# A change to a kernel

A Trainium2 kernel in Tile. Each change is traced through the code before it is run; then its result is given, and at the end why.

## The inputs

From the reference program:

~~~python
D_MODEL = 1024
BATCH = 1
SEQ = 1024
DEPTH = 1
D_HY = D_MODEL
HY_ORDER = 2
HY_SHORT_CONV = 3
HY_EMB_DIM = 33
HY_FILTER_HIDDEN = 64
HY_FAST_DECAY_PCT = 0.3
HY_SLOW_DECAY_PCT = 1.5
HY_DECAY_TARGET = 1e-2
HY_FILTER_OUT_STD = 0.01
HY_COLS = (HY_ORDER + 1) * D_HY
SSD_EXPAND = 2
D_SSM = SSD_EXPAND * D_MODEL
SSD_HEADDIM = 64
SSD_HEADS = D_SSM // SSD_HEADDIM
SSD_GROUPS = 8
SSD_STATE = 128
SSD_CONV = 5
SSD_CHUNK = 128
SSD_CONV_DIM = D_SSM + 2 * SSD_GROUPS * SSD_STATE
SSD_DT_MIN = 1e-3
SSD_DT_MAX = 1e-1
SSD_COLS = D_SSM + SSD_CONV_DIM + 2 * SSD_HEADS
N_BRANCH = 2
GATE_COLS = N_BRANCH * D_MODEL
IN_COLS = HY_COLS + SSD_COLS + GATE_COLS
N_EXPERTS = 64
TOP_K = 8
N_EXPERT_GROUPS = 8
TOPK_GROUPS = 4
D_EXPERT = 256
D_SHARED = 256
ROUTED_SCALE = 2.5
MOE_BLOCK = 128
DN_ALPHA = (2.0 * DEPTH) ** 0.25
DN_BETA = (8.0 * DEPTH) ** -0.25
LN_EPS = 1e-5
RMS_EPS = 1e-5
kernel_name = "hyena_ssd_gated_moe_deepnorm_block"
~~~

The reference program's inputs, by name, type and shape:

~~~text
x: float32 [1, 1024, 1024]
w_in: float32 [1, 1024, 11328]
b_in: float32 [1, 11328]
hy_conv_w: float32 [1, 3, 3072]
hy_conv_b: float32 [1, 3072]
hy_f_w1: float32 [1, 33, 64]
hy_f_b1: float32 [1, 64]
hy_f_freq1: float32 [1, 64]
hy_f_w2: float32 [1, 64, 64]
hy_f_b2: float32 [1, 64]
hy_f_freq2: float32 [1, 64]
hy_f_w3: float32 [1, 64, 64]
hy_f_b3: float32 [1, 64]
hy_f_freq3: float32 [1, 64]
hy_f_w4: float32 [1, 64, 4096]
hy_bias: float32 [1, 2, 1024]
ssd_conv_w: float32 [1, 5, 4096]
ssd_conv_b: float32 [1, 4096]
ssd_dt_bias: float32 [1, 2, 32]
ssd_a_log: float32 [1, 2, 32]
ssd_d: float32 [1, 32]
ssd_norm_w: float32 [1, 2048]
w_hy_branch: float32 [1, 1024, 1024]
w_ssd_branch: float32 [1, 2048, 1024]
w_out: float32 [1, 1024, 1024]
b_out: float32 [1, 1024]
ln1_g: float32 [1, 1024]
ln1_b: float32 [1, 1024]
router_w: float32 [1, 1024, 64]
router_bias: float32 [1, 64]
exp_w_gate: float32 [1, 64, 1024, 256]
exp_w_up: float32 [1, 64, 1024, 256]
exp_w_down: float32 [1, 64, 256, 1024]
sh_w_gate: float32 [1, 1024, 256]
sh_w_up: float32 [1, 1024, 256]
sh_w_down: float32 [1, 256, 1024]
ln2_g: float32 [1, 1024]
ln2_b: float32 [1, 1024]
~~~

## The kernel

This version passes the check below. Parts that the changes do not touch are left out, as marked.

~~~python
import math
from contextlib import ExitStack, contextmanager
import numpy as np
import concourse.bass as bass
import concourse.tile as tile
from concourse import mybir
from concourse._compat import with_exitstack
F32 = mybir.dt.float32
F32R = mybir.dt.float32r
BF = mybir.dt.bfloat16
I32 = mybir.dt.int32
I16 = mybir.dt.int16
AF = mybir.ActivationFunctionType
ALU = mybir.AluOpType
PSUM = bass.MemoryType.PSUM
X_AXIS = mybir.AxisListType.X
P = 128
# ... lines 18 to 20 left out
L = 1024
KT = D // P
ALPHA = 2.0 ** 0.25
def bcast(ap, dims):
    return bass.AP(ap.tensor, ap.offset, dims)
def free(v, dims):
    return bass.AP(v.tensor, v.offset, [list(v.ap[0])] + dims)
# ... lines 28 to 30 left out
class Kern:
# ... lines 32 to 53 left out
    def bank(self, tag="A"):
        return self.psp.tile([P, 512], F32, name="bank" + tag, tag="bank" + tag, bufs=self.pscfg[tag])
    def split(self, src, hi, lo, lo_eng=None, scale=1.0):
        nc = self.nc
        nc.scalar.activation(hi, src, AF.Copy, scale=scale)
        (lo_eng or nc.vector).tensor_tensor(lo, src, hi.bitcast(F32), ALU.subtract)
    def mm3(self, out, sh, sl, mh, ml, first, last):
        mm = self.nc.tensor.matmul
        mm(out, sh, mh, start=first, stop=False)
        mm(out, sh, ml, start=False, stop=False)
        mm(out, sl, mh, start=False, stop=last)
# ... lines 65 to 108 left out
    def load_xt(self, pool, lp):
        nc, a = self.nc, self.a
        self.xt = [None, None]
        for h in (1, 0):
            self.xt[h] = [pool.tile([P, 4, L], F32R, name=f"xt{n}{h}") for n in "hl"]
# ... lines 114 to 119 left out
        for i, t in enumerate(rows):
            for h in range(2):
# ... lines 122 to 125 left out
                src = ps.rearrange("p (j t) -> p j t", t=P)
                self.split(src, *[v[:, :, i * P:(i + 1) * P] for v in self.xt[h]])
# ... lines 128 to 132 left out
    def w_split(self, pool, raw, n=P):
        hi = pool.tile([P, KT, P], F32R, name="whi", bufs=2)
        lo = pool.tile([P, KT, P], F32R, name="wlo", bufs=2)
        self.split(raw[:, :, :n], hi[:, :, :n], lo[:, :, :n], self.nc.gpsimd)
        return hi, lo
    def proj_cm(self, w, n, hook):
        hi, lo = w
        ps = [self.bank()[:n, :], self.bank()[:n, :]]
        mm = self.nc.tensor.matmul
        for k in range(KT):
            hook(k)
            xh, xl = [v[:, k % 4] for v in self.xt[k // 4]]
            for wt, x, f, l in ((hi, xh, 1, 0), (hi, xl, 0, 0), (lo, xh, 0, 1)):
                for h in range(2):
                    mm(ps[h], wt[:, k, :n], x[:, h * 512:(h + 1) * 512],
                       start=(k == 0 and f == 1), stop=(k == KT - 1 and l == 1))
# ... lines 149 to 155 stand in the diff
        t = pool.tile([P, n], F32, name=name, bufs=bufs)
        self.nc.sync.dma_start(t, src.to_broadcast([P, n]) if False else bass.AP(src.tensor, src.offset, [[0, P], [1, n]]))
        return t
    def dt_jobs(self, pool, tmp, tmp2):
        nc, a = self.nc, self.a
        TT, STT, TS = nc.vector.tensor_tensor, nc.vector.scalar_tensor_tensor, nc.vector.tensor_scalar
        cols = [a["b_in"][0, 9216:9280], a["ssd_dt_bias"].rearrange("o d h -> (o d h)")]
        bt = [pool.tile([64, 1], F32, name=f"dtb{i}") for i in range(2)]
        for t, v in zip(bt, cols):
            nc.sync.dma_start(t, bass.AP(v.tensor, v.offset, [[1, 64], [1, 1]]))
        al = self.rowb(pool, a["ssd_a_log"].rearrange("o d h -> o (d h)"), 64, "alog")
        self.drow = self.rowb(pool, a["ssd_d"], 32, "drow")
        ones = pool.tile([P, P], F32, name="onesm")
        nc.vector.memset(ones, 1.0)
        TT(bt[0], bt[0], bt[1], ALU.add)
        nc.scalar.activation(al, al, AF.Exp)
        TS(al, al, -1.0, None, ALU.mult)
        ta = tmp.tile([P, 8, 256], F32, name="zs", bufs=1).rearrange("p a b -> p (a b)")
        tb = tmp2.tile([P, 8, 256], F32, name="st", bufs=1).rearrange("p a b -> p (a b)")
        x, e, s, s2 = [ta[:, i * 512:(i + 1) * 512] for i in range(4)]
        q, av = tb[:, 0:512], tb[:, 512:1024]
        at = tb[:64, 1024:2048]
        def c3(v):
            return v.rearrange("p (c h) -> p c h", h=64)
        def evac(ps):
            raw = ta[:64, 0:L]
            for h in range(2):
                nc.scalar.activation(raw[:, h * 512:(h + 1) * 512], ps[h], AF.Identity, bias=bt[0])
        def chain():
            raw = ta[:64, 0:L]
# ... lines 186 to 190 left out
            nc.scalar.activation(e, e, AF.Exp, scale=-1.0)
            TS(s, e, 2.0, None, ALU.add)
# ... lines 193 to 195 left out
            TS(q, s2, 2.0 / 17, 2.0 / 15, ALU.mult, ALU.add)
            for n in (13, 11, 9, 7, 5, 3, 1):
                TT(q, q, s2, ALU.mult)
                TS(q, q, 2.0 / n, None, ALU.add)
            TT(q, q, s, ALU.mult)
            self.dt = pool.tile([P, 8, 64], F32, name="dt")
            STT(self.dt, c3(x), 0.0, c3(q), ALU.max, ALU.add)
            TT(c3(av), self.dt, bass.AP(al.tensor, al.offset, [list(al.ap[0]), [0, 8], [1, 64]]), ALU.mult)
        def sums():
# ... lines 205 to 209 left out
            psE = self.bank("O")
            nc.tensor.matmul(psE, ones, av, start=True, stop=True)
            self.A, self.eA, self.cdec, self.wst = [pool.tile([P, 8, 64], F32, name=n)
                                                    for n in ("Acs", "eA", "cdec", "wst")]
            nc.scalar.copy(self.A, c3(psA))
            nc.scalar.activation(self.eA, c3(psA), AF.Exp)
            nc.scalar.activation(self.cdec, c3(psE), AF.Exp)
            TT(self.wst, c3(psE), self.A, ALU.subtract)
            nc.scalar.activation(self.wst, self.wst, AF.Exp)
            TT(self.wst, self.wst, self.dt, ALU.mult)
        def atr():
            for h in range(2):
                pt = self.bank("SY"[h])
                for j in range(4):
                    nc.tensor.transpose(pt[:64, j * P:(j + 1) * P], self.A[:, h * 4 + j, :], self.ident)
# ... lines 225 to 230 stand in the diff
        TT, STT, TS = nc.vector.tensor_tensor, nc.vector.scalar_tensor_tensor, nc.vector.tensor_scalar
        GT = nc.gpsimd.tensor_tensor
        S = {}
        def hb(t, c, d, n):
            v = t[:, c, d * 32 + 4 * g:d * 32 + 4 * g + 4]
            return bass.AP(v.tensor, v.offset, [list(v.ap[0]), [1, 4], [0, n]])
        def hq(v):
            return v.rearrange("p (h q) -> p h q", q=64)
        def tr(src, dst, h, tag):
            ps = self.bank(tag)
            for j in range(4):
                c = h * 4 + j
                nc.tensor.transpose(ps[:, j * P:(j + 1) * P], src[:, c * P:(c + 1) * P], self.ident)
            nc.scalar.copy(dst[:, h * 4:h * 4 + 4, :], ps.rearrange("p (j t) -> p j t", t=P))
        def t1():
            S["B"] = pool2.tile([P, 8, P], F32, name="Btok", bufs=1)
            for h in range(2):
                tr(tl["B"], S["B"][:, :, :], h, "SO"[h])
        def t1x():
            S["X"] = pool.tile([P, 8, 256], F32, name="Xtok", bufs=1)
            tr(tl["xs0"], S["X"][:, :, 0:P], 1, "S")
        def t2():
            tr(tl["xs1"], S["X"][:, :, P:256], 1, "O")
            tr(tl["xs0"], S["X"][:, :, 0:P], 0, "S")
            tr(tl["xs1"], S["X"][:, :, P:256], 0, "Y")
            S["xw"] = {}
            for c in range(7, 0, -1):
                weigh(c, 1)
        def weigh(c, d):
            xw = pool.tile([P, 256], F32, name="xw", bufs=7)
            GT(hq(xw), hq(S["X"][:, c, :]), hb(self.wst, c, d, 64), ALU.mult)
            S["xw"][d, c] = xw
        def states():
            S["st"] = pool2.tile([P, 8, 256], F32, name="st", bufs=1)
# ... lines 265 to 273 stand in the diff
                ps = self.bank("OSYOSYO"[7 - c])
                nc.tensor.matmul(ps[:, 0:256], S["B"][:, c, :], S["xw"][1, c], start=True, stop=True)
                if c == 7:
                    nc.vector.tensor_copy(st[:, c], ps[:, 0:256])
                else:
                    TT(hq(tf), hq(st[:, c + 1]), hb(self.cdec, c, 1, 64), ALU.mult)
# ... lines 280 to 296 stand in the diff
            S["bcs"] = bcs
        def zs_tr(q):
            if "zs" not in S:
                S["zs"] = pool.tile([P, 8, 256], F32, name="zs", bufs=1)
            for h in range(2):
                tr(tl[f"z{q}"], S["zs"][:, :, q * P:(q + 1) * P], h, "SY"[h])
        def pe1(c):
            tok = slice(c * P, (c + 1) * P)
            cs = self.bank("S")
            nc.tensor.matmul(cs[:, 0:P], tl["B"][:, tok], tl["C"][:, tok], start=True, stop=True)
# ... lines 307 to 314 stand in the diff
            M = S["M"].pop(c)
# ... lines 316 to 380 stand in the diff
            nc.scalar.activation(off[:, 0], yz, AF.Square, accum_out=S["ss"][:, c:c + 1])
        def post1():
            ss = S["ss"]
            TS(ss, ss, 1.0 / 256, 4e-5, ALU.mult, ALU.add)
            S["rs"] = pool.tile([P, 8], F32, name="rs", bufs=2)
            self.rsqrt(S["rs"], ss, pool, 8)
            for c in range(8):
                yz = S["zs"][:, c, :]
                nc.scalar.activation(yz, yz, AF.Copy, scale=S["rs"][:, c:c + 1])
        def post2(q):
            yo = S["zs"][:, :, q * P:(q + 1) * P]
            for h in range(2):
                pt = self.bank("SY"[h])
                for j in range(4):
# ... lines 395 to 401 stand in the diff
            pass
    def rsqrt_steps(self, out, v, pool, n):
        nc = self.nc
        TT, TS = nc.vector.tensor_tensor, nc.vector.tensor_scalar
        t = pool.tile([P, n], F32, name="rsq_t", bufs=2)
        sh = pool.tile([P, n], I32, name="rsq_i", bufs=2)
        TS(sh, v.bitcast(I32), 1, None, ALU.logical_shift_right)
        TS(out.bitcast(I32), sh, -1.0, float(0x5F3759DF), ALU.mult, ALU.add)
        for _ in range(3):
            yield
            TT(t, out, out, ALU.mult)
            TT(t, t, v, ALU.mult)
            yield
            TS(t, t, -0.5, 1.5, ALU.mult, ALU.add)
            TT(out, out, t, ALU.mult)
    def front(self):
        nc, tc, a = self.nc, self.tc, self.a
        self.yss_d = self.scratch("yss", (2048, L))
        self.hy_d = self.scratch("hyc", (3, D, L))
        self.gate_d = self.scratch("gate", (2048, L))
        with ExitStack() as c2:
            c2.enter_context(tc.manual_schedule(engines=MANUAL))
            c2.enter_context(self.psum(A=4, S=1, O=2, Y=1))
            pp = c2.enter_context(tc.tile_pool(name="parp", bufs=1))
            xp = tc.alloc_tile_pool(name="xp", bufs=1, side="right")
            wp = tc.alloc_tile_pool(name="wp", bufs=2, side="right")
# ... lines 428 to 431 left out
            with tc.tile_pool(name="xload", bufs=1) as lp:
# ... lines 433 to 443 left out
                for i, _ in enumerate(xt):
                    if i == 4:
                        ws = {0: self.w_split(wp, raws.pop(0), 64)}
            sp = c2.enter_context(tc.tile_pool(name="sp", bufs=1, reuse_waits="tile"))
            sq = tc.alloc_tile_pool(name="sq", bufs=1)
# ... lines 449 to 451 left out
            units = [("dt", 0)] + [(n, 0) for n in ("xs0", "xs1", "B", "C")]
            start = []
            for g in range(8):
# ... lines 455 to 458 left out
                fill = [(gates if n == "gate" else hy).pop(0) for n in kinds]
                units += [("z0", g), ("z1", g)]
                if g < 7:
                    units += [("xs0", g + 1)] + fill[:2] + [("xs1", g + 1)] + fill[2:] + [("B", g + 1), ("C", g + 1)]
# ... lines 463 to 467 left out
            tl = [dict() for _ in range(8)]
            jobs = [self.ssd_jobs(sp, sq, g, tl[g]) for g in range(8)]
            def chan(kind, i):
# ... lines 471 to 474 left out
                return {"dt": 9216, "B": 7168 + i * P, "C": 8192 + i * P, "hy": i * P, "gate": 9280 + i * P}[kind]
# ... lines 476 to 481 left out
            def split(u):
                if u < len(units):
                    ws[u] = self.w_split(wp, raws.pop(u), width(u))
            def evac(u, ps):
# ... lines 486 to 489 left out
                if kind == "gate":
                    t = wp.tile([P, L], F32, name="accf", bufs=2)
                    for h in range(2):
                        nc.scalar.activation(t[:, h * 512:(h + 1) * 512], ps[h], AF.Tanh, bias=gb[:, i:i + 1], scale=0.5)
                    return t
                brow = chan(kind, i) // P
                if kind in ("z0", "z1"):
                    t, pad = wp.tile([P, L], F32, name="accf", bufs=2), 0
                else:
                    t, pad = wp.tile([P, L + 4], F32, name="pin", bufs=2), (1 if kind == "hy" else 2)
                    nc.gpsimd.memset(t[:, 0:pad], 0.0)
                    nc.gpsimd.memset(t[:, pad + L:pad + L + pad], 0.0)
                for h in range(2):
                    nc.scalar.activation(t[:, pad + h * 512:pad + (h + 1) * 512], ps[h], AF.Identity,
                                         bias=self.pcol(self.c_bin, brow))
                return t
            def post(u, t):
                kind, i = units[u]
                STT = nc.vector.scalar_tensor_tensor
# ... lines 509 to 512 left out
                elif kind == "hy":
                    acc = wp.tile([P, L], F32, name="accf", bufs=2)
                    self.conv(t, acc, 3, [self.pcol(self.c_hcw, k * 24 + i) for k in range(3)], self.pcol(self.c_hcb, i))
                    if i >= 16:
                        v = t[:, 0:L].rearrange("p (q c) -> p q c", q=2)
                        self.fold(acc, v)
                        acc = t[:, 0:L]
                    stores.append((u + 2, lambda: nc.sync.dma_start(self.hy_d[i // 8, i % 8 * P:(i % 8 + 1) * P, :], acc)))
                elif kind in ("z0", "z1"):
                    th = wp.tile([P, L + 4], F32, name="pin", bufs=2)[:, 0:L]
                    nc.scalar.activation(th, t, AF.Tanh, scale=0.5)
                    STT(t, th, 1.0, t, ALU.add, ALU.mult)
                    tl[i][kind] = t
                else:
                    r = (chan(kind, i) - 5120) // P
                    acc = sq.tile([P, L], F32, name="acc" + kind, bufs=1)
                    self.conv(t, acc, 5, [self.hcol(self.c_scw, k * 32 + r) for k in range(5)], self.hcol(self.c_scb, r))
                    tl[i][kind] = acc
                    def silu():
                        th = t[:, 0:L]
                        nc.scalar.activation(th, acc, AF.Tanh)
                        STT(acc, th, 1.0, acc, ALU.add, ALU.mult)
# ... lines 535 to 539 left out
            def at(slot, when, f):
                slots.setdefault(slot, {}).setdefault(when, []).append(f)
            whi = sp.tile([P, 2, 2, 512], F32R, name="Xtok", bufs=1)
            for e in range(2):
                at(0, "begin", lambda e=e: w4[e].send(whi))
                at(1, "begin", lambda e=e: next(w4[e], None))
            def params():
                next(par)
                nc.vector.tensor_scalar(gb, self.par[:, self.c_bgate:self.c_bgate + 16], 0.5, None, ALU.mult)
            at(0, 5, params)
            at(1, 7, dt[1])
            at(start[7] + 11, 3, lambda: next(self.flt))
            at(4, 2, dt[2])
            at(4, 6, dt[3])
            for g in range(8):
                j = jobs[g]
                b = start[g]
                at(b, 7, j["t1"])
                at(b, 7, j["t1x"])
                at(b + 1, 3, j["t2"])
                at(b + 1, "end", j["states"])
                at(b + 2, 1, j["states1"])
# ... lines 562 to 567 stand in the diff
                    at(b + 3 + c, 7, lambda j=j, c=c: j["pe3"](c))
                    at(b + 4 + c, "begin", lambda j=j, c=c: j["side_c"](c))
                at(b + 11, "begin", j["post1"])
                for q in range(2):
                    def f(j=j, q=q, sl=b + 11 + q):
                        j["post2"](q)()
                    at(b + 11 + q, 7 - 6 * q, f)
            def run(slot, when):
                for f in slots.get(slot, {}).get(when, []):
                    f()
            mlp = self.mlp_jobs(dp)
            for i, fs in enumerate(mlp):
                sl = start[i // 2] + (3 if i % 2 == 0 else 7)
                if i % 3 == 0:
                    at(sl - 2, "begin", fs.pop(0))
                for f, (q, w) in zip(fs, ((0, 7), (1, "begin"), (2, "begin"), (3, "begin"), (3, "side"), (4, "begin"))):
                    at(sl + q, w, f)
            pend, late = None, []
            nslot = max(len(units), max(slots) + 1) + 3
            for u in range(nslot):
                load(u + 2)
                split(u + 1)
                while late:
                    late.pop(0)()
                run(u, "begin")
                if u < len(units):
                    ps = self.proj_cm(ws.pop(u), width(u), lambda k: run(u, k))
# ... lines 595 to 621 left out
    def mlp_jobs(self, pool):
        nc, a = self.nc, self.a
        STT, TS = nc.vector.scalar_tensor_tensor, nc.vector.tensor_scalar
        self.S_d = self.scratch("S", (P, 2, L))
        ws, cols, st = [], [], {}
# ... lines 627 to 639 left out
        def job(h, li):
            sl = slice(h * 256, (h + 1) * 256)
            def load():
                z = pool.tile([64, 256], F32, name="fcur", bufs=2)
                nc.sync.dma_start(z[:33], a["c_zt"][:, sl])
                st["cur"] = z
            def mul():
                kin = 33 if li == 0 else 64
                st["ps"] = self.py[:64, 256:512]
                nc.tensor.matmul(st["ps"], ws[li][:kin], st["cur"][:kin], start=True, stop=True)
            def f():
                ps = st["ps"]
                arg = pool.tile([64, 256], F32, name="farg", bufs=1)
                rn = pool.tile([64, 256], F32, name="frn", bufs=1)
                TS(arg, ps, cols[li][:, 0:1], cols[li][:, 1:2], ALU.add, ALU.mult)
                TS(rn, arg, 1.0 / (2 * math.pi), MAG, ALU.mult, ALU.add)
                TS(rn, rn, MAG, None, ALU.subtract)
                for cc in (c1, c2, c3):
                    STT(arg, rn, -cc, arg, ALU.mult, ALU.add)
                TS(arg, arg, PI, -PI, ALU.min, ALU.max)
                nxt = pool.tile([64, 256], F32, name="fcur", bufs=2)
                nc.scalar.activation(nxt, arg, AF.Sin)
                st["cur"] = nxt
                st["nxt"] = nxt
            if li < 2:
                return [load, mul, f] if li == 0 else [mul, f]
            def halves(m):
                def g():
                    src, d = st["nxt"], -1 if m else 1
                    hi = pool.tile([64, 256], F32R, name="farg", bufs=1)
                    lo = pool.tile([64, 256], F32R, name="frn", bufs=1)
                    st["hl"] = hi, lo
                    for o, s0, step, n in ((0, 0, 4, 64), (64, 2, 4, 64), (128, 1, 2, 128)):
                        v = src[:, s0 + (n - 1) * step:s0 + (n - 1) * step + 1] if m else src[:, s0:s0 + 1]
                        v = free(v, [[d * step, n]])
                        nc.scalar.activation(hi[:, o:o + n], v, AF.Copy)
                        nc.vector.tensor_tensor(lo[:, o:o + n], v, hi[:, o:o + n].bitcast(F32), ALU.subtract)
                def store():
# ... lines 678 to 684 left out
                    for t, r in zip(st["hl"], (0, 64)):
# ... lines 686 to 690 left out
    def w4_split(self, pool, e):
        nc, a = self.nc, self.a
        GT = nc.gpsimd.tensor_tensor
        c = slice(e * 512, e * 512 + 512)
        raw = pool.tile([P, 2, 512], F32, name="accf", bufs=2)
        for o in range(2):
            src = a["hy_f_w4"][0, :, o * 2048:(o + 1) * 2048].rearrange("f (d c) -> f d c", d=2)
            nc.sync.dma_start(raw[o * 64:(o + 1) * 64], src[:, :, c])
        whi = yield
        t = pool.tile([P, L + 4], F32, name="pin", bufs=2)[:, 0:L].rearrange("p (d c) -> p d c", d=2)
        nc.vector.tensor_tensor(t[:, 0], raw[:, 0], raw[:, 1], ALU.add)
        nc.vector.tensor_tensor(t[:, 1], raw[:, 0], raw[:, 1], ALU.subtract)
        hi, lo = whi[:, e], raw.bitcast(F32R)
        nc.scalar.activation(hi, t, AF.Copy)
        GT(lo, t, hi.bitcast(F32), ALU.subtract)
# ... lines 706 to 708 left out
    def fold(self, u, sd):
# ... lines 710 to 712 left out
        nc.gpsimd.tensor_tensor(sd[:, 1], rev, u[:, 512:1024], ALU.subtract)
# ... lines 714 to 716 left out
    def hy_prep(self):
# ... lines 718 to 720 left out
        S, w4h, w4l = self.S, self.w4h, self.w4l = [None, None], [None, None], [None, None]
        for m in (1, 0):
            w4h[m] = pool.tile([P, 2, D], F32R, name=f"w4h{m}")
            w4l[m] = pool.tile([64, 2, D], F32R, name=f"w4l{m}")
            S[m] = pool.tile([P, L], F32R, name=f"hS{m}")
# ... lines 726 to 728 left out
        def s_load(m):
            nc.gpsimd.dma_start(S[m], self.S_d[:, m])
            load(m, slice(0, 256))
# ... lines 732 to 736 left out
        for m in range(2):
            load(m, slice(256, D))
    def hyena(self):
        nc, a, tc = self.nc, self.a, self.tc
        self.K_d = self.scratch("K", (2, 4, 4, P, 1024))
        self.yhy_d = self.scratch("yhy", (D, L))
        if True:
# ... lines 744 to 749 left out
            nc.scalar.activation(self.neg[:, 0], self.ident, AF.Copy, scale=-1.0)
# ... lines 751 to 754 left out
    def conv_load(self, part, b, j, pool, tag, bufs):
        t = pool.tile([P, L], F32, name=tag, bufs=bufs)
# ... lines 757 to 769 left out
    def analyse(self, k, j, tag):
        nc = self.nc
        TT, STT = nc.vector.tensor_tensor, nc.vector.scalar_tensor_tensor
# ... lines 773 to 776 left out
        sd = self.folds.pop((k, j))
        los = []
        for q in range(2):
# ... lines 780 to 788 left out
            nc.scalar.activation(hi[:, 0], ps[:, 0], AF.Copy)
            nc.scalar.activation(hi[:, 1], ps[:, 1], AF.Copy, scale=self.sgn if q else 1.0)
            los.append((q, ps, hi, lo))
        def low():
            for q, ps, hi, lo in los:
                if q == 0:
                    nc.tensor.matmul(ps, self.neg[:, 0], hi, start=False, stop=True, skip_group_check=True)
                    nc.scalar.activation(lo, ps, AF.Copy)
                else:
                    for p in range(2):
                        nc.tensor.matmul(ps[:, p], self.neg[:, p], hi[:, p], start=False, stop=p == 1, skip_group_check=True)
                    nc.scalar.activation(lo[:, 0], ps[:, 0], AF.Copy)
                    nc.scalar.activation(lo[:, 1], ps[:, 1], AF.Copy, scale=self.sgn)
        return low
    def hy_filters(self):
        nc, a, tc = self.nc, self.a, self.tc
        TT = nc.vector.tensor_tensor
        prep = self.hy_prep()
        next(prep)
        S, w4h, w4l = self.S, self.w4h, self.w4l
# ... lines 809 to 822 left out
        def gen(i, t, tag="B", lo=nc.gpsimd):
# ... lines 824 to 826 left out
            ch = slice(b * 256, (b + 1) * 256)
            kk[i, t] = kh, kl = [kp.tile([P, 512], F32R, name=n, bufs=10) for n in ("kh", "kl")]
            c0 = slice(t * P, t * P + P)
# ... lines 830 to 838 left out
            TT(kr, p3, bass.AP(d.tensor, d.offset, [list(d.ap[0]), [0, 2], [1, 256]]), ALU.mult)
            self.split(kr.rearrange("p o c -> p (o c)"), kh, kl, lo)
        def prod(i, cos, t0, n, ksl):
            ps = self.bank()
            for t in range(n):
                kh, kl = kk[i, t0 + t]
                self.mm3(ps, cos[:, 0, t, ksl], cos[:, 1, t, ksl], kh, kl, t == 0, t == n - 1)
# ... lines 846 to 858 left out
        for t in range(8):
            gen(0, t, "A", (nc.gpsimd, nc.vector)[t % 2])
        yield
        Fm = self.Fm = self.fp.tile([P, 2, 3, 2, 512], F32R, name="Fm")
        with ExitStack() as cx:
            cx.enter_context(self.psum(A=6, B=2))
            pool = cx.enter_context(tc.tile_pool(name="hf2", bufs=1, reuse_waits="tile"))
            next(prep, None)
            for i, (b, m) in enumerate(steps):
# ... lines 868 to 871 left out
                for kt in range(2):
                    a_, b_ = slice(kt * P, (kt + 1) * P), slice((kt + 2) * P, (kt + 3) * P)
# ... lines 874 to 882 left out
                    TT(ev[1], p0, s2, ALU.subtract)
                    for q, ksl in enumerate((a_, b_)):
                        po = prod(i, coso, 4, 4, ksl)
# ... lines 886 to 889 left out
                        e3, p3 = [v.rearrange("p (o c) -> p o c", o=2) for v in (ev[q], po)]
                        TT(kout[:, :, 0], e3, p3, ALU.add)
                        TT(kout[:, :, 1], e3, p3, ALU.subtract)
# ... lines 893 to 896 left out
                        if len(pend) > 1:
                            pend.pop(0)()
# ... lines 899 to 908 left out
    def hy_convs(self):
        nc, a, tc = self.nc, self.a, self.tc
        TT = nc.vector.tensor_tensor
        GT = nc.gpsimd.tensor_tensor
        mm = nc.tensor.matmul
        def ap(v, dims):
            return bass.AP(v.tensor, v.offset, [list(v.ap[0])] + dims)
        with ExitStack() as cx:
            cx.enter_context(self.psum(A=2, I=2, C=2))
# ... lines 918 to 921 left out
            gts, zs, Z, inv, fw, sto = {}, {}, {}, {}, {}, []
# ... lines 923 to 926 left out
            def fold(k):
# ... lines 928 to 933 left out
                for j, u in enumerate(zs.pop(b)):
                    sd = self.fp.tile([P, L], F32, name="sd", bufs=2).rearrange("p (q c) -> p q c", q=2)
                    self.fold(u, sd)
                    self.folds[k, j] = sd
            def forward(k, kt):
# ... lines 939 to 942 left out
                ksl = slice(kt * P, (kt + 1) * P)
                ps = self.bank2("A")
                for par in range(2):
                    for q in range(2):
# ... lines 947 to 949 left out
                        fy, fs = (ty, ksl) if ty < 3 else (1, slice((kt + 2) % 4 * P, ((kt + 2) % 4 + 1) * P))
                        for mt in range(2):
                            self.mm3(out, Fm[:, 0, fy, mt, fs], Fm[:, 1, fy, mt, fs], sh[:, ty, mt], sl[:, ty, mt],
                                     mt == 0, mt == 1 and not edge)
                        if edge:
                            self.mm3(out, Fm[0:1, 0, 2, 0, ksl], Fm[0:1, 1, 2, 0, ksl], sh[0:1, 2, 0], sl[0:1, 2, 0],
# ... lines 956 to 959 left out
            def combine(k, kt):
                ps, yc = fw.pop((k, kt))
                U = pool.tile([P, 2, 2, 256], F32, name="U", bufs=2)
# ... lines 963 to 969 left out
                TT(ud, x, y, ALU.subtract)
                yield
                K = self.Kt.pop((k, kt))
                M = [pool.tile([P, 2, 2, 256], F32, name=f"M{q}", bufs=1) for q in range(2)]
                u0 = U[:, 0, 0, 0:1]
                ux = ap(u0, [[256, 2], [512, 2], [1, 256]])
                TT(M[0], ux, K, ALU.mult)
                kx = ap(K[:, 1, 0, 0:1], [[-512, 2], [256, 2], [1, 256]])
                TT(M[1], ux, kx, ALU.mult)
                GT(U[:, 0], M[0][:, 0], M[0][:, 1], ALU.add)
                GT(U[:, 1], M[1][:, 0], M[1][:, 1], ALU.subtract)
                def fin():
                    zt = pool.tile([P, 2, 2, 256], F32, name="zt", bufs=1)
                    TT(zt[:, 0], U[:, :, 0], U[:, :, 1], ALU.add)
                    if kt < 2:
                        d0, d1 = U[:, :, 0], U[:, :, 1]
                    else:
                        d0, d1 = ap(U[:, 0, 0, 0:1], [[768, 2], [1, 256]]), ap(U[:, 0, 1, 0:1], [[256, 2], [1, 256]])
                    TT(zt[:, 1], d0, d1, ALU.subtract)
                    for par in range(2):
                        zf = zt[:, par]
                        zh, zl = [pz.tile([P, 2, 256], F32R, name=f"z{n}{par}", bufs=6 + par) for n in "hl"]
                        nc.scalar.activation(zh, zf, AF.Copy)
                        (TT if k == N - 1 and kt > 1 else GT)(zl, zf, zh.bitcast(F32), ALU.subtract)
                        Z[k, kt, par] = zh, zl
                yield fin
            def products(ps, k, j, par, kts):
                cs = slice(j * P, (j + 1) * P)
                for kt in kts:
                    for rq in range(2):
                        zh, zl = [z[:, rq, cs] for z in Z[k, kt, par]]
                        st, en = rq == 0 and kt == 0, rq == 1 and kt == 3
                        if par == 0:
                            c = slice(0, 258) if rq == 0 else slice(258, 514)
# ... lines 1004 to 1012 left out
                        else:
                            mm(out, zh, ih, start=st, stop=False)
                        mm(out, zh, il, start=False, stop=False)
                        mm(out, zl, ih, start=False, stop=en)
            def inverse(k, j, par, ps=None):
# ... lines 1018 to 1034 left out
                else:
                    nc.scalar.copy(g[:, 0:256], ps[:, 0:256])
                    for q in range(2):
                        nc.scalar.activation(ap(g[:, 256 + q:257 + q], [[2, 128]]), ap(ps[:, 256 + q:257 + q], [[2, 128]]),
                                             AF.Copy, scale=2.0 * q - 1.0)
# ... lines 1040 to 1129 left out
    def merge(self):
        nc, a, tc = self.nc, self.a, self.tc
        TT, STT, TS = nc.vector.tensor_tensor, nc.vector.scalar_tensor_tensor, nc.vector.tensor_scalar
        GT = nc.gpsimd.tensor_tensor
# ... lines 1134 to 1136 left out
        p1 = tc.alloc_tile_pool(name="mg", bufs=1, reuse_waits="tile")
# ... lines 1138 to 1225 left out
        with ExitStack() as cx:
            cx.callback(p1.release)
            pool = cx.enter_context(tc.tile_pool(name="mh", bufs=1, reuse_waits="tile"))
            wp = tc.alloc_tile_pool(name="mw", bufs=1, side="right", reuse_waits="tile")
# ... lines 1230 to 1299 left out
            st, mr = {}, {}
            def stats(hf, c):
                if c == 0:
                    st[hf] = pool.tile([P, 4, 4, 6], F32, name="ln_st")
# ... lines 1304 to 1332 left out
            def sh_load(q):
                sh[q] = r = ld()
                if q < 4:
                    v = r.rearrange("p (k c) -> p k c", k=2)
                    for c, nm in enumerate(("sh_w_gate", "sh_w_up")):
                        src = a[nm][0].rearrange("(p j) c -> p j c", p=P)
# ... lines 1339 to 1356 left out
            def sh_h(sg):
                hb = p1.tile([P, 1024], F32R, name="ld", bufs=4)
# ... lines 1359 to 1368 left out
            def rest(hb):
                for t in range(2, 8):
# ... lines 1371 to 1373 left out
                    hb = sh_h(sg)
# ... lines 1375 to 1416 left out
            hb = sh_h(sg)
            for t in range(4, 8):
# ... lines 1419 to 1422 left out
                if t == 4:
                    for _ in sh_down(0, hb):
                        pass
                    hb = sh_h(sg1)
# ... lines 1427 to 1448 left out
    def moe(self):
        nc, a, tc = self.nc, self.a, self.tc
        TT, STT, TS = nc.vector.tensor_tensor, nc.vector.scalar_tensor_tensor, nc.vector.tensor_scalar
        caps = [c for n, c in a.get("prof", CAPS) for _ in range(n)]
        with ExitStack() as cx:
# ... lines 1454 to 1468 left out
            def w_load(p):
# ... lines 1470 to 1472 left out
                eng = nc.gpsimd if q == 2 else nc.sync
# ... lines 1474 to 1495 left out
            def w_lo(p, c=slice(0, 2048)):
                if p >= 192:
                    return
                eng = nc.gpsimd if p % 3 == 2 else nc.vector
# ... lines 1500 to 1509 left out
            def xpose(b):
# ... lines 1511 to 1516 left out
                for h in range(2):
# ... lines 1518 to 1521 left out
                    src = ps.rearrange("p (j t) -> p j t", t=P)[:, :, :n]
# ... lines 1523 to 1633 left out
            st = {}
            def stats(i, h):
                if h == 0:
                    st[i] = pool.tile([P, 2, 6], F32, name="f_st", bufs=2)
# ... lines 1638 to 1702 left out
    def swi_h(self, pool, sg, n, hb=None):
# ... lines 1704 to 1709 left out
        if hb is None:
            hb = pool.tile([P, 2, 2, P], F32R, name="hb", bufs=2)
# ... lines 1712 to 1740 left out
    def both_h(self, pool, sg, n):
# ... lines 1742 to 1747 left out
        hb = pool.tile([P, 2, 2, P], F32R, name="hb", bufs=2)
# ... lines 1749 to 1759 left out
    def overflow_table(self, caps, w):
        nc = self.nc
        TT, STT, TS = nc.vector.tensor_tensor, nc.vector.scalar_tensor_tensor, nc.vector.tensor_scalar
# ... lines 1763 to 1822 left out
    def overflow(self):
        nc, a, tc = self.nc, self.a, self.tc
        mid, aux, misc = free, self.aux, self.misc
        TT, STT, TS = nc.vector.tensor_tensor, nc.vector.scalar_tensor_tensor, nc.vector.tensor_scalar
        RED = nc.vector.tensor_reduce
        tabf_d, tabi_d = self.tabf_d, self.tabi_d
        with tc.tile_pool(name="ovp", bufs=1) as pool:
            n = nc.values_load(self.nover[0:1, 0:1], min_val=0, max_val=64)
            with tc.For_i(0, n) as q:
# ... lines 1832 to 1877 left out
                hb = pool.tile([P, 2, P], F32, name="ov_hb")
# ... lines 1879 to 1895 left out
    def slot_index(self, pool, tb, misc, tag, n, bufs):
        nc = self.nc
        TT, STT, TS = nc.vector.tensor_tensor, nc.vector.scalar_tensor_tensor, nc.vector.tensor_scalar
# ... lines 1899 to 1911 left out
    def slot_tables(self, pool, group, tabs, bufs, ohs=None):
        nc, mid, aux, misc = self.nc, free, self.aux, self.misc
        TT = nc.vector.tensor_tensor
# ... lines 1915 to 1958 left out
    def route(self, psl):
# ... lines 1960 to 1967 left out
        TT, STT, TS = nc.vector.tensor_tensor, nc.vector.scalar_tensor_tensor, nc.vector.tensor_scalar
# ... lines 1969 to 2056 left out
        def ranked(tt_, dst, copy):
            po = self.bank("B")
# ... lines 2059 to 2126 left out
def consts():
# ... lines 2128 to 2152 left out
    def cs(fn, m):
# ... lines 2154 to 2205 left out
~~~

## The check

Each version is built for the chip and then run in the instruction-level simulator with its race detector on. The run must end, and the outputs must be finite and agree with the reference within bounds. A version can fail by a data race, a semaphore race, a deadlock, NaN or inf, wrong values, a read of memory that it has not written, or a refusal by the build. The simulator fills memory that was never written with NaN and refuses most reads of bytes that still belong to an earlier tile. Tile gives a tile its slot at its first write; tiles of one tag take their slots in the order in which the code first writes them, while other ready work may be reordered; a deadlock over slots is found when the kernel is built.

## Change 1, to the kernel above

~~~diff
--- before.py
+++ after.py
@@ -149,7 +149,7 @@
         return ps
     def conv(self, pin, acc, taps, wcols, bcol):
         nc = self.nc
-        nc.vector.tensor_scalar(acc, pin[:, 0:L], wcols[0], bcol, ALU.mult, ALU.add)
+        nc.scalar.activation(acc, pin[:, 0:L], AF.Identity, bias=bcol, scale=wcols[0])
         for k in range(1, taps):
             nc.vector.scalar_tensor_tensor(acc, pin[:, k:k + L], wcols[k], acc, ALU.mult, ALU.add)
     def rowb(self, pool, src, n, name, bufs=1):
@@ -225,6 +225,7 @@
                 nc.vector.tensor_copy(at[:, h * 512:(h + 1) * 512], pt[:64, :])
             self.at_d = self.scratch("at", (64, L))
             nc.sync.dma_start(self.at_d, at)
+            TS(self.A, self.A, -1.0, None, ALU.mult)
         return evac, chain, sums, atr
     def ssd_jobs(self, pool, pool2, g, tl):
         nc, a = self.nc, self.a
@@ -265,9 +266,14 @@
             S["tf"] = pool.tile([P, 256], F32, name="tf", bufs=1)
             back(7, 3)
             weigh(0, 0)
+            weigh(1, 0)
             load_bc(0)
             S["ss"] = pool.tile([P, 8], F32, name="ss", bufs=2)
             S["off"], S["py"], S["M"] = {}, {}, {}
+            S["y"] = pool.tile([P, 8, 256], F32, name="yt", bufs=1)
+            y4, x4 = [v.rearrange("p c (h q) -> p h c q", q=64) for v in (S["y"], S["X"])]
+            for h in range(4):
+                nc.scalar.activation(y4[:, h], x4[:, h], AF.Copy, scale=self.drow[:, 4 * g + h:4 * g + h + 1])
         def back(c0, c1):
             st, tf = S["st"], S["tf"]
             for c in range(c0, c1, -1):
@@ -280,17 +286,8 @@
                     TT(st[:, c], tf, ps[:, 0:256], ALU.add)
         def states1():
             back(3, 0)
-            c_split(0)
-            S["R"] = pool2.tile([P, 2, 512], F32R, name="sR", bufs=1)
-            r_split(S["R"], S["st"][:, 1], 1, nc.vector)
-        def c_split(c):
-            S["c"] = pool.tile([P, 2, P], F32R, name="Chl", bufs=2)
-            self.split(tl["C"][:, c * P:(c + 1) * P], S["c"][:, 0], S["c"][:, 1], nc.vector)
-        def r_split(R, src, d, eng):
-            v = slice(d * 256, d * 256 + 256)
-            self.split(src, R[:, 0, v], R[:, 1, v], eng)
         def load_bc(c):
-            bcs = pool2.tile([P, 2, 4, P], F32, name="bcs", bufs=2)
+            bcs = pool2.tile([P, 2, 4, P], F32, name="bcs", bufs=1)
             for d in range(2):
                 s = self.at_d[d * 32 + 4 * g, c * P:(c + 1) * P]
                 nc.sync.dma_start(bcs[:, d], bass.AP(s.tensor, s.offset, [[0, P], [L, 4], [1, P]]))
@@ -307,8 +304,10 @@
             if c < 7:
                 nc.tensor.matmul(cs[:, P:P + 256], S["B"][:, c, :], S["xw"][0, c], start=True, stop=True)
             po = self.bank("O")
-            v = slice(0 if c > 0 else 256, 512 if c < 7 else 256)
-            self.mm3(po[:, v], S["c"][:, 0], S["c"][:, 1], S["R"][:, 0, v], S["R"][:, 1, v], True, True)
+            if c > 0:
+                nc.tensor.matmul(po[:, 0:256], tl["C"][:, tok], S["sF"], start=True, stop=True)
+            if c < 7:
+                nc.tensor.matmul(po[:, 256:512], tl["C"][:, tok], S["st"][:, c + 1], start=True, stop=True)
             S["cs"], S["off"][c] = cs, po
         def pe3(c):
             py = self.py = self.bank("Y")
@@ -316,65 +315,54 @@
             for h in range(4):
                 nc.tensor.matmul(py[:, h * 64:(h + 1) * 64], M[:, h], S["X"][:, c, h * 64:(h + 1) * 64], start=True, stop=True)
             S["py"][c] = py
+        def side_e(c):
+            E = S["E"] = pool.tile([P, 2, 4, P], F32, name="Em", bufs=1)
+            bcs = S["bcs"]
+            for d in range(2):
+                for h in range(4):
+                    j = d * 32 + 4 * g + h
+                    nc.scalar.activation(E[:, d, h], bcs[:, d, h], AF.Identity, bias=self.A[:, c, j:j + 1])
+            TT(E[:, 0], E[:, 0], E[:, 1], ALU.min)
+            if c < 7:
+                load_bc(c + 1)
         def side_a(c):
-            cs = S["cs"]
+            cs, E = S["cs"], S["E"]
+            nc.scalar.activation(E[:, 0], E[:, 0], AF.Exp)
+            if c < 7:
+                if c == 0:
+                    S["sF"] = pool.tile([P, 256], F32, name="sF", bufs=2)
+                    nc.vector.tensor_copy(S["sF"], cs[:, P:P + 256])
+                else:
+                    tf = pool.tile([P, 256], F32, name="tf", bufs=1)
+                    TT(hq(tf), hq(S["sF"]), hb(self.cdec, c, 0, 64), ALU.mult)
+                    TT(S["sF"], tf, cs[:, P:P + 256], ALU.add)
             cbm = pool.tile([P, 2, P], F32, name="cbm", bufs=1)
             v = cs[:, 0:P]
             TT(cbm, bass.AP(v.tensor, v.offset, [list(v.ap[0]), [0, 2], [1, P]]), self.mask, ALU.mult)
-            if c < 7:
-                sF = pool.tile([P, 256], F32, name="sF", bufs=2) if c == 0 else S["sF"]
-                S["R"] = pool2.tile([P, 2, 512], F32R, name="sR", bufs=1)
-                if c == 0:
-                    nc.vector.tensor_copy(sF, cs[:, P:P + 256])
-                else:
-                    tf = pool.tile([P, 256], F32, name="tf", bufs=1)
-                    TT(hq(tf), hq(S["sF"]), hb(self.cdec, c, 0, 64), ALU.mult)
-                    TT(sF, tf, cs[:, P:P + 256], ALU.add)
-                S["sF"] = sF
-                r_split(S["R"], sF, 0, nc.vector)
-                if c < 6:
-                    r_split(S["R"], S["st"][:, c + 2], 1, nc.vector)
-                c_split(c + 1)
-            E = pool.tile([P, 4, P], F32, name="Em", bufs=2)
-            bcs = S["bcs"]
-            TT(E, bcs[:, 0], hb(self.A, c, 0, P), ALU.subtract)
-            for h in range(4):
-                j = 4 * g + h
-                STT(E[:, h], bcs[:, 1, h], self.A[:, c, 32 + j:33 + j], E[:, h], ALU.subtract, ALU.min)
-            nc.scalar.activation(E, E, AF.Exp)
-            W = pool.tile([P, 4, P], F32, name="Wm", bufs=2)
-            W2 = pool.tile([P, 4, P], F32, name="Wm2", bufs=1)
-            for h in range(4):
-                j = 4 * g + h
-                nc.gpsimd.tensor_scalar(W[:, h], cbm[:, 0], self.dt[:, c, j:j + 1], 0.0, ALU.mult, ALU.add)
-                nc.gpsimd.tensor_scalar(W2[:, h], cbm[:, 1], self.dt[:, c, 32 + j:33 + j], 0.0, ALU.mult, ALU.add)
-            GT(W, W, W2, ALU.add)
-            S["W"], S["E"] = W, E
-            dv = self.drow[:, 4 * g:4 * g + 4]
-            y = pool.tile([P, 256], F32, name="yt", bufs=2)
-            GT(hq(y), hq(S["X"][:, c, :]), bass.AP(dv.tensor, dv.offset, [list(dv.ap[0]), [1, 4], [0, 64]]), ALU.mult)
-            S["y", c] = y
-            if c < 6:
-                weigh(c + 1, 0)
-            if c < 7:
-                load_bc(c + 1)
+            W = S["W"] = pool.tile([P, 2, 4, P], F32, name="Wm", bufs=2)
+            for d in range(2):
+                for h in range(4):
+                    j = d * 32 + 4 * g + h
+                    nc.scalar.activation(W[:, d, h], cbm[:, d], AF.Copy, scale=self.dt[:, c, j:j + 1])
+            if c < 5:
+                weigh(c + 2, 0)
         def side_b(c):
             W = S["W"]
-            TT(W, W, S["E"], ALU.mult)
-            S["M"][c] = W
+            TT(W[:, 0], W[:, 0], W[:, 1], ALU.add)
+            TT(W[:, 0], W[:, 0], S["E"][:, 0], ALU.mult)
+            S["M"][c] = W[:, 0]
         def side_c(c):
-            py, po, y, zs = S["py"].pop(c), S["off"].pop(c), S.pop(("y", c)), S["zs"]
+            py, po, zs = S["py"].pop(c), S["off"].pop(c), S["zs"]
+            y = S["y"][:, c, :]
             off = pool.tile([P, 2, 256], F32, name="off", bufs=1)
+            d0, d1 = 1 if c == 0 else 0, 1 if c == 7 else 2
+            e = self.eA[:, c, 4 * g:4 * g + 4]
+            e = bass.AP(e.tensor, e.offset + 32 * d0, [list(e.ap[0]), [32, d1 - d0], [1, 4], [0, 64]])
             p4 = po.rearrange("p (d h q) -> p d h q", d=2, q=64)
             o4 = off.rearrange("p d (h q) -> p d h q", q=64)
-            for d in range(2):
-                if (d == 0 and c == 0) or (d == 1 and c == 7):
-                    continue
-                TT(o4[:, d], p4[:, d], hb(self.eA, c, d, 64), ALU.mult)
+            TT(o4[:, d0:d1], p4[:, d0:d1], e, ALU.mult)
             TT(y, y, py[:, 0:256], ALU.add)
-            for d in range(2):
-                if (d == 0 and c == 0) or (d == 1 and c == 7):
-                    continue
+            for d in range(d0, d1):
                 TT(y, y, off[:, d], ALU.add)
             yz = zs[:, c, :]
             TT(yz, y, yz, ALU.mult)
@@ -395,7 +383,7 @@
                     nc.tensor.transpose(pt[:, j * P:(j + 1) * P], S["zs"][:, h * 4 + j, q * P:(q + 1) * P], self.ident)
                 nc.scalar.activation(yo[:, h * 4:h * 4 + 4], pt.rearrange("p (j t) -> p j t", t=P), AF.Copy, scale=self.pcol(self.c_norm, 2 * g + q))
             return lambda: nc.sync.dma_start(self.yss_d[g * 256 + q * P:g * 256 + (q + 1) * P, :].rearrange("p (j t) -> p j t", t=P), yo)
-        return dict(states1=states1, t1x=t1x, t1=t1, t2=t2, states=states, zs_tr=zs_tr, pe1=pe1, pe3=pe3, side_a=side_a, side_b=side_b,
+        return dict(states1=states1, t1x=t1x, t1=t1, t2=t2, states=states, zs_tr=zs_tr, pe1=pe1, pe3=pe3, side_e=side_e, side_a=side_a, side_b=side_b,
                     side_c=side_c, post1=post1, post2=post2)
     def rsqrt(self, out, v, pool, n):
         for _ in self.rsqrt_steps(out, v, pool, n):
@@ -562,6 +550,7 @@
                 for q in range(2):
                     at(b + 2 + q, 3, lambda j=j, q=q: j["zs_tr"](q))
                 for c in range(8):
+                    at(b + 2 + c, "begin", lambda j=j, c=c: j["side_e"](c))
                     at(b + 2 + c, 4, lambda j=j, c=c: j["pe1"](c))
                     at(b + 2 + c, "side", lambda j=j, c=c: j["side_a"](c))
                     at(b + 2 + c, "side", lambda j=j, c=c: j["side_b"](c))
~~~

### Trace

**Step 1. The hunks, in order.**
- `conv`: the first tap moves from VectorE to ScalarE (`acc`, `pin`, `wcols[0]`, `bcol`).
- `atr`: `self.A` is negated in place after the `at_d` store.
- `states`: adds `weigh(1, 0)` and a tile `S["y"]` (tag `yt`, [P,8,256], bufs 1) filled by four activations.
- `states1`, `c_split`, `r_split`: tags `Chl` and `sR` go; `bcs` drops to one buffer.
- `pe1`: `po` comes from two F32 matmuls on `S["sF"]` and `S["st"]`.
- `side_e` is new (`Em`, [P,2,4,P], bufs 1); `side_a`, `side_b`, `side_c` are rewritten; `Wm` becomes [P,2,4,P], `Wm2` goes.
- The job dict and the schedule gain `side_e` at `b + 2 + c`, "begin".

**Step 2. `conv` on ScalarE.** `AF.Identity, bias=bcol, scale=wcols[0]` gives scale·in + bias, which is what mult then add gave. The Trainium skill (ScalarE: Activation LUTs) allows both as [128,1] pointers. `pcol` values already serve as bias in `evac` and as scale in `post2`. The body of `hcol` is left out; it fed a per-partition scalar operand before. All three operands are SBUF. The STT taps that follow on VectorE read `acc`, a tracked cross-engine dependence.

**Step 3. Can the first write of `acc`, now in ScalarE's queue, close a cycle over a slot?** The first write keeps its place in the code, so the question is whether it can stand before the last reader of the slot's old tile. The longest-held is `accB`, read last by `pe1(7)` at b+9. `pe1(7)` needs an "O" bank of two. Banks of c=5 and c=6 hold them until `side_c(5)` at b+9 "begin", a VectorE job. Had `post` for the next B stood before that job, the old VectorE first tap would have waited for `pe1(7)` while `side_c(5)` sat behind it. Slot spacing and the placement of `post` are left out, but that chain implies the write comes later in code order. `accf` is already first written by ScalarE in `evac`. No cycle appears in the printed lines.

**Step 4. The sign of `self.A`.** The transposes in `atr` read positive A, `at` goes to `at_d`, and the last line negates. `sums`, which runs at (4,2), used positive A for `wst` and `eA`; `atr` runs at (4,6). After that the only printed reader is `side_e`: `AF.Identity, bias=self.A[:, c, j:j + 1]`, giving bcs − A. The old code computed `bcs[:, 0] - A` and `bcs[:, 1] - A[..32+j]`, then min. With j = d·32+4g+h the two agree. Both old readers of A as a positive value were removed in `side_a`. The sign closes.

**Step 5. `bcs` with one buffer.** `load_bc(0)` is in `states` (b+1, "end"). `side_e(0)` at b+2 "begin" takes `bcs = S["bcs"]`, runs eight activations, then `load_bc(1)` writes the slot after those reads. Middle: `side_e(3)` reads chunk 3, loads chunk 4. Last: `side_e(7)` loads nothing. No later reader of `bcs` exists, since `side_a` now reads only `E`. The DRAM read of `at_d` follows the store from slot 4, and the first load is after `start[0]`. Each load is behind only its own reads.

**Step 6. `Em` with one buffer.** c=0: written at b+2 begin, min in place, exp and multiply in "side" of b+2. c=1 writes at b+3 begin, after `side_b(0)` in the code. E values: the min of forward and backward differences, so exp gets the same arguments as before.

**Step 7. `xw`, seven slots.** `t2` writes d=1 for c=7..1. `back(7,3)` reads 7,6,5,4 before `weigh(0,0)` and `weigh(1,0)`, which take the slots of 7 and 6. `side_a(0)` writes chunk 2 into that of 5, `side_a(1)` chunk 3 into 4, `side_a(2)` chunk 4 into 3, freed by `states1` at b+2. The last, `side_a(4)`, writes chunk 6 into 1. `pe1(c)` needs chunks 0..6 (`if c < 7`), and each is made two slots ahead. All seven names exist before use.

**Step 8. `sF` and `po`.** Is `sF` written before `pe1` reads it? `pe1(0)` skips it (`if c > 0`). `side_a(0)` copies `cs`; `pe1(1)` reads it at b+3. `side_a(1)` sets sF·cdec(1) + cs(1) after `pe1(1)` has read. `pe1(7)` reads what `side_a(6)` left; `side_a(7)` skips. In the backward half, `pe1(0)` at (b+2,4) reads st[1], made by `back(3,0)` at (b+2,1); `pe1(6)` reads st[7]. The next group's `st` comes at its own b+1.
Both matmuls carry `start=True` in one bank. The skill's PSUM page says that clears bits, not data, over the bank; neither half accumulates, so the other half survives. F32 operands of 256 columns match the existing `S["B"]` matmul.

**Step 9. `side_a` and `side_b`.** `W[:, d, h]` is cbm[:, d] times dt at j, as the removed GpSimd lines had it. Then the halves are added, multiplied by E[:,0], and `M` is [P,4,P], which `pe3` indexes as `M[:, h]`. `Wm` has two buffers; `pe3(c)` at (b+3+c, 7) precedes the "side" of c+2. `cbm` and `dt` are SBUF.

**Step 10. `yt`.** `states` runs after `t2` filled both halves of `X` at (b+1,3). `y4[:, h]` is [P,8,64], and `drow` has 32 columns with index at most 31. Each `side_c(c)` updates its own chunk. The slot is rewritten by the next group at its b+1 "end"; the last reader is b+11 "begin". That needs a spacing of about ten slots or more. The spacing lines are left out, but `Xtok`, with one buffer, is rewritten from the next group's b, 7 on, while `pe3(7)` reads it at b+10, 7, asking for the same.

**Step 11. `side_c`.** c=0: d0=1, d1=2, offset +32, reads po[256:512], which is written. Middle: both halves. c=7: d0=0, d1=1, reads only po[0:256]. `e` has three free dims, [32,·],[1,4],[0,64]; `TT(M[0], ux, K)` uses as many. One PSUM input per instruction holds throughout. `off[:,0]` is written by Square without a prior read at c=0. Nothing unwritten is read.

**Step 12. Space.** `sp`: yt +6 KiB, Wm and Wm2 +2, Chl −2, Em 0, hence +6. `sq`: sR −4, bcs −4, hence −8. While both live the total falls by 2 KiB. If some pool replaces `sq` while `sp` lives, 6 KiB would matter; those lines are left out.

**Step 13. Weighing.** No fault follows from the printed lines. The riskiest new access is the single `bcs` slot, rewritten in `side_e` itself; `load_bc(c + 1)` stands after the activations that read it, and that closes it. What remains uncertain is space after `sq` and the hidden slot spacing. The forecast is that the check is passed.

Verdict before the run: it passes the check (chance of passing: 82 in 100).

### Result

The version passed the check.

## Why change 1 passed

A near version produced NaN or inf:

~~~text
NonfiniteError: dt.float32@bcs_918_set+640:[[1024, 128], [1, 128]]_acted has 2725 nonfinite elements, 16.632080078125%
~~~

From that version to this one:

~~~diff
--- before.py
+++ after.py
@@ -322,9 +322,11 @@
                 for h in range(4):
                     j = d * 32 + 4 * g + h
-                    nc.scalar.activation(E[:, d, h], bcs[:, d, h], AF.Exp, bias=self.A[:, c, j:j + 1])
+                    nc.scalar.activation(E[:, d, h], bcs[:, d, h], AF.Identity, bias=self.A[:, c, j:j + 1])
+            TT(E[:, 0], E[:, 0], E[:, 1], ALU.min)
             if c < 7:
                 load_bc(c + 1)
         def side_a(c):
-            cs = S["cs"]
+            cs, E = S["cs"], S["E"]
+            nc.scalar.activation(E[:, 0], E[:, 0], AF.Exp)
             if c < 7:
                 if c == 0:
@@ -343,6 +345,4 @@
                     j = d * 32 + 4 * g + h
                     nc.scalar.activation(W[:, d, h], cbm[:, d], AF.Copy, scale=self.dt[:, c, j:j + 1])
-            E = S["E"]
-            TT(E[:, 0], E[:, 0], E[:, 1], ALU.min)
             if c < 5:
                 weigh(c + 2, 0)
~~~

The place most likely to break is the move of the subtraction to ScalarE. `side_e` forms bcs − A for both directions over a whole 128×128 tile, with no triangle cut off first. Away from its own triangle a difference can be large and positive, and the exponential of that overflows fp32. Two lines keep it right: `TT(E[:, 0], E[:, 0], E[:, 1], ALU.min)` in `side_e`, and only afterwards `nc.scalar.activation(E[:, 0], E[:, 0], AF.Exp)` in `side_a`. The min keeps the decaying difference, so the exponential stays finite.

The near version put `AF.Exp` in the eight activations themselves and took the min afterwards. Its message names an activation output read from `bcs`, with 2725 nonfinite elements: 2725 of 16384 is 16.632%, so the tile is one [128, 128] head.

Exp is monotone, so min after exp would give the same number where one argument is not positive; likely no inf would then reach an output. The rule that decides is the check's: a nonfinite value in an activation's output on the way fails. It comes from the message and the stated check. A chip run of the near version is not run.

The earlier passing kernel was protected likewise: its `STT(..., ALU.subtract, ALU.min)` stood before `nc.scalar.activation(E, E, AF.Exp)`.

The trace in hindsight. The forecast was right. Step 6 decided it: min in place, then exp, "exp gets the same arguments as before". It never asked what exp would do on the discarded side, so the overflow risk was closed without being named; step 13 ranked `bcs` as riskiest instead.

Step 7 is false in "each is made two slots ahead": chunk 0 is made at b+1 "end" and read at b+2, one slot ahead; chunks 1 to 6 are two. The order still holds. Step 4 is loose in saying that `sums` used A for `eA`: the printed line reads `psA`, and only `wst` reads `self.A` there; the sign argument stands. The space sums of step 12 recount to +6 and −8 KiB.

Steps 3, 10 and 12 leaned on left-out spacing and pool lines; the pass settles those doubts for the build and simulator.

To carry over. When a change moves an exponential relative to a min or a mask, evaluate its argument on the elements that are later discarded: an overflow there fails this check even if the final value would be finite.
